# A change to a kernel

A Trainium2 kernel in raw Bass. Each change is traced through the code before it is run; then its result is given, and at the end why.

## The inputs

From the reference program:

~~~python
D_MODEL = 1024
BATCH = 1
SEQ = 256
DEPTH = 2
GRID_W = 64
CTX_LEN = 256
N_MIXERS = 2
HEAD_DIM = 64
NORM_EPS = 1e-6
ATTN_SCALE = HEAD_DIM ** -0.5
A_HEADS = 16
A_KV_HEADS = 4
A_GROUP = A_HEADS // A_KV_HEADS
A_WIDTH = A_HEADS * HEAD_DIM
A_KV_WIDTH = A_KV_HEADS * HEAD_DIM
A_IN = 2 * A_WIDTH + 2 * A_KV_WIDTH
ROPE_THETA = 10000.0
ROPE_AXIS_DIM = HEAD_DIM // 2
ROPE_HALF = ROPE_AXIS_DIM // 2
Q_BLOCK = 128
B_HEADS = 16
B_WIDTH = B_HEADS * HEAD_DIM
B_IN = 4 * B_WIDTH
WIN_R = 8
WIN_C = 16
N_A_LAYERS = (DEPTH + N_MIXERS - 1) // N_MIXERS
N_B_LAYERS = DEPTH // N_MIXERS
N_HEADS = 16
HEAD_DIM_2 = D_MODEL // N_HEADS
MOBA_BLOCK = 256
MOBA_TOPK = 3
N_BUCKETS = 32
MAX_DISTANCE = 128
D_FF = 2816
N_EXPERTS = 8
TOP_K = 2
D_FF_EXPERT = 3584
N_DENSE = (DEPTH + 1) // 2
N_MOE = DEPTH // 2
RMS_EPS = 1e-6
NEG_BIG = -1e30
_drawn_inputs = setup_inputs
def setup_inputs(seed=0):
    out = dict(first_inputs(seed))
    for name, value in second_inputs(seed + 1).items():
        if name != "x":
            out[name + "_2"] = value
    return out
def setup_inputs(seed=0):
    import zlib
    import numpy as np
    out = dict(_drawn_inputs(seed))
    spreads = {}
    factors = {'norm_g': 8.0,
     'a_q_norm_g': 4.456,
     'a_k_norm_g': 8.0,
     'b_rpb': 34.095,
     'final_norm_2': 7.937}
    for name, (base, spread) in spreads.items():
        noise = np.random.default_rng([zlib.crc32(name.encode()), seed]).standard_normal(out[name].shape)
        drawn = base * np.exp(spread * noise) if base else spread * noise
        out[name] = __import__('jax').numpy.asarray(drawn.astype(out[name].dtype))
    for name, factor in factors.items():
        out[name] = (out[name] * factor).astype(out[name].dtype)
    return out
~~~

## The kernel

This version passes the check below. Parts that the changes do not touch are left out, as marked.

~~~python
from contextlib import ExitStack
import numpy as np
import concourse.bass as bass
from concourse import mybir
ALU = mybir.AluOpType
ACT = mybir.ActivationFunctionType
AX = mybir.AxisListType
F32 = mybir.dt.float32
F32R = mybir.dt.float32r
I32 = mybir.dt.int32
U32 = mybir.dt.uint32
P = 128
D = 1024
CH = D // P
TOK = 256
TT = TOK // P
# ... lines 17 to 19 left out
GRID_W = 64
GROWS = TOK // GRID_W
RPB_R, RPB_C = 15, 31
BUCKETS = 32
FF = 2816
EXP, FE = 8, 3584
# ... lines 26 to 28 left out
MODS = [(0, (0, 2)), (0, (1, 3)), (0, (4, 5)), (1, (0, 2)), (1, (1, 3)), (1, (4, 5))]
# ... lines 30 to 33 left out
TILE = 32
WIDE, NARROW = 3, 2
RANK_AT = [0, 4, 1, 2, 5, 3, 6, 7]
FIRST_VISITS = [WIDE, NARROW, WIDE, WIDE, NARROW, WIDE]
WIDE_RANKS = 4
SLOTS = WIDE * TILE
# ... lines 40 to 43 left out
PASSES = [(0, 512), (4 * 512, 384)]
# ... lines 45 to 50 left out
V_NORM, V_BMOD, V_MIX, V_FFN, V_C, V_FINAL = 0, 16, 64, 80, 96, 112
NVEC = 120
def shape_constants():
    f = np.float32
    tok = np.arange(TOK)
# ... lines 56 to 85 left out
def build(nc, A, out):
    scratch = nc.dram_tensor("t5_rows", [HEADS, T5W], F32, kind="Internal").ap()
# ... lines 88 to 210 left out
    PIECES = [(2, 1, 1), (2, 2, 2), (2, 2, 1), (2, 2, 1), (1, 1, 0), (2, 0, 0)]
    OUT_PAIRS = {6: ([(0, 0), (0, 1)], [(1, 0), (1, 1)], [(2, 0), (2, 1)]), 7: ([(3, 0), (3, 1)], [(4, 0)], []),
                 8: ([(5, 0)], [], []), 9: ([(4, 1), (5, 1), (6, 0), (6, 1)], [], []), 10: ([(7, 0), (7, 1)], [], [])}
    def fill(st, j, part=None):
# ... lines 215 to 218 left out
        first = sum(sum(c) for c in PIECES[:j])
# ... lines 220 to 252 left out
    with top:
        semaphores = {}
        def sem(name):
            if name not in semaphores:
                semaphores[name] = top.enter_context(nc.semaphore(name))
            return semaphores[name]
        def sb(name, shape, dt=F32, ctx=top):
            return ctx.enter_context(nc.sbuf_tensor(name, shape, dt))
        bank = [top.enter_context(nc.psum_tensor(f"bank{i}", [P, 512], F32)) for i in range(8)]
        xs = sb("xs", [P, 2 * TT, D])
# ... lines 263 to 266 left out
        eye = ident[:, 0:P]
        vec_t = sb("vec_t", [P, NVEC])
        ones = sb("ones", [P, TOK])
        mix_gain = sb("mix_gain", [P, CH])
        stat = sb("stat", [P, 16])
# ... lines 272 to 275 left out
        gate_b = sb("gate_b", [P, 2, D])
# ... lines 277 to 342 left out
        act_f = sb("act_f", [P, WIDE, 512])
        xe = sb("xe", [P, CH, SLOTS])
        act_s = sb("act_s", [P, WIDE, 512])
        act_t = sb("act_t", [P, WIDE * FE // 4])
        y_row = sb("y_row", [P, WIDE, D // 4])
        pick = sb("pick", [P, TT, SLOTS])
        pick_g = sb("pick_g", [P, TT, WIDE * P])
        pick_gt = sb("pick_gt", [P, WIDE, TOK])
        current = sb("current", [P, 6])
# ... lines 352 to 358 left out
        facts = sb("facts", [P, 6, EXP])
# ... lines 360 to 373 left out
        over_base = sb("over_base", [P, MAXOVER])
        over_tmp = sb("over_tmp", [P, MAXOVER, OVERS * EXP])
        ids_f = sb("ids_f", [P, 16])
        ids = sb("ids", [P, 16], I32)
        token_h = xs[:, TT:2 * TT, :]
# ... lines 379 to 394 stand in the diff
            s = n % RING
            if s < 3:
                return ring_t[:, (1, 2, 0)[s], :]
            if s < 7:
                return ring_h[:, s - 3, :]
# ... lines 400 to 402 left out
        visit_units = [(kind, p, c) for p in range(2) for kind in (1, 3) for c in range(CH)]
        hidden_rows = []
        for p, (first, width) in enumerate(PASSES):
            chunks = 4 * width // P
            each = [2] * CH if p == 0 else [2, 1] * (CH // 2)
            for j in range(CH):
                visit_units.append((2, p, j))
                hidden_rows.append((first // P + sum(each[:j]), each[j]))
        NV = len(visit_units)
        def hidden_chunks(p, j):
# ... lines 413 to 427 stand in the diff
            return act_t[:, c:c + width]
        def result_bank(t, last=False):
            if last:
                return bank[6 + t][:, 0:TOK]
# ... lines 432 to 464 left out
        x_used = sem("expert_unit_used")
# ... lines 466 to 521 left out
        def reached(st, role, n):
            stages = list(signals[role])
            return stage_sem[role], sum(signals[role][s] for s in stages[:stages.index(st)]) + n
# ... lines 525 to 557 left out
        rows_turned = [q for q in range(len(MODS)) if MODS[q][1] != (4, 5)]
# ... lines 559 to 563 left out
        def ff_banks(g):
            first = (g - group_at["ff"]) % 2 * 2
# ... lines 566 to 585 left out
        def _(sp):
# ... lines 587 to 597 left out
            def load_near_bias(heads):
                rpb = A["b_rpb"].tensor
                for h in heads:
# ... lines 601 to 603 left out
                    for t in range(TT):
                        for half in range(2):
                            r = 2 * t + 1 - half
                            src = bass.AP(rpb, h * RPB_R * RPB_C + (7 - r) * RPB_C + 15 - (GRID_W - 1),
                                          [[1, GRID_W], [RPB_C, GROWS], [1, GRID_W]])
                            dst = near_bias(h)[half * GRID_W:(half + 1) * GRID_W, t, :]
                            sp.dma_start(dst.rearrange("p (r c) -> p r c", r=GROWS), src)\
                              .then_inc(sem(f"near_landed_{h % NEAR_RING}"), 16)
            def load_t5_bias():
                sp.wait_ge(sem("t5_rows_stored"), 16)
                for h in range(HEADS):
                    for t, c0, n, dst in t5_bias(h):
                        src = bass.AP(scratch.tensor, h * T5W + P * (1 - t), [[1, P], [1, n]])
# ... lines 617 to 633 stand in the diff
                if n == 2:
                    for tokens, src in ((slice(0, TT), A["x"]), (slice(TT, 2 * TT), A["ctx"])):
                        sp.dma_start(xs[:, tokens, :], src[0].rearrange("(t p) d -> p t d", p=P)).then_inc(sem("x_landed"), 16)
                if n == step_unit("b_in", 5, 0):
                    sp.wait_ge(*reached("n1", "transposed", CH))
# ... lines 639 to 675 left out
            for t in range(TT):
                sp.dma_start(out[0, t * P:(t + 1) * P, :], xs[:, TT + t, :]).then_inc(sem("stored"), 16)
            sp.wait_ge(sem("stored"), 16 * TT)
        @block.scalar
        def _(act):
            state = {"split": 0}
            def load(dst, src, name, n=16):
                act.dma_start(dst, src).then_inc(sem(name), n)
# ... lines 684 to 700 left out
            def split(upto):
                while state["split"] < min(upto, NS):
# ... lines 703 to 709 left out
                    nc.scalar.activation(w_hi[:, split_slot(m), :], raw_unit(m), ACT.Copy).then_inc(hi_ready, 1)
# ... lines 711 to 718 left out
            nc.scalar.activation(prob[0:HEADS, 0, 0:TOK], bank[7][0:HEADS, 0:TOK], ACT.Copy).then_inc(sem("t5_copied"), 1)
# ... lines 720 to 722 left out
            def keep_mod_row(q):
                l, blocks = MODS[q]
                wait_used(act, unit_at[f"mod{l}", blocks[1], 1])
                if q in rows_turned[1:]:
                    act.wait_ge(sem("mod_turned"), rows_turned.index(q))
                if q == 5:
                    act.wait_ge(sem("gate_spread"), 4)
                nc.scalar.activation(mod_row_of(q)[:], mod_bank(q)[:], ACT.Copy).then_inc(sem("mod_row_ready"), 1)
            def norm_squares(st, tiles, x_done):
                for t in range(tiles):
# ... lines 733 to 735 left out
                    nc.scalar.activation(prob[:, 1:3, :].rearrange("p a n -> p (a n)"), xs[:, t, :], ACT.Square,
                                         accum_out=stat[:, t:t + 1]).then_inc(stage_sem["squares"], 1)
            def norm(st, tiles, x_done, read_before, midway=None):
# ... lines 739 to 743 left out
                for c in range(CH):
# ... lines 745 to 759 left out
                    nc.scalar.activation(h_hi[:, c, 0:tiles * P], work[:, c % 2, 0:tiles * P], ACT.Copy).then_inc(stage_sem["h_hi"], 1)
            def late_norm(st, read_before):
# ... lines 762 to 765 left out
                for c in range(CH):
                    act.wait_ge(*reached(st, "transposed", c + 1))
                    nc.scalar.activation(h_hi[:, c, 0:TOK], late_turned(c), ACT.Copy, scale=late_gain(st, c)).then_inc(stage_sem["h_hi"], 1)
            def row_squares(st, src, x_done, sums):
                for t in range(TT):
                    act.wait_ge(*x_done)
                    act.wait_ge(*reached(st, "squares", t))
                    nc.scalar.activation(prob[:, 1:3, :].rearrange("p a n -> p (a n)"), src(t), ACT.Square,
                                         accum_out=stat[:, sums + t:sums + t + 1]).then_inc(stage_sem["squares"], 1)
# ... lines 775 to 798 left out
            def attention_by_two(st):
                ends, n = group_ends(st), len(plans[st])
                for j in range(n // 2 + 6):
                    if 0 < j < n // 2:
                        exponentials(st, j)
                    for u in (2 * j - 4, 2 * j - 3):
# ... lines 805 to 809 left out
                        nc.scalar.activation(prob_t_slot(u), bank[T_BANK[st][u % 2]][:], ACT.Copy).then_inc(stage_sem["prob_t"], 1)
                    u = 2 * (j - 5) + 1
                    if u in ends:
                        p = ends[u]
                        act.wait_ge(*reached(st, "gated", p + 1))
                        nc.scalar.activation(attended(0, st, p), gated_half(p), ACT.Copy).then_inc(stage_sem["out_hi"], 1)
# ... lines 816 to 825 left out
            def attention_b(evac):
                plan = plans["b"]
                for j in range(B_ROUNDS + 3):
# ... lines 829 to 831 left out
                    for u, i in ((2 * j - 2, 2 * j), (2 * j - 1, 2 * j + 1)):
                        if 0 <= u < len(plan):
# ... lines 834 to 836 left out
                            nc.scalar.activation(prob_t_slot(u), bank[T_BANK["b"][0]][:], ACT.Copy).then_inc(stage_sem["prob_t"], 1)
# ... lines 838 to 840 left out
                    if j % 2 and 0 <= (j - 3) // 2 < PAIRS:
                        p = (j - 3) // 2
                        act.wait_ge(*reached("b", "gated", p + 1))
                        nc.scalar.activation(attended(0, "b", p), gated_half(p), ACT.Copy).then_inc(stage_sem["out_hi"], 1)
            def attention_filled(st, evac):
# ... lines 846 to 851 left out
                for j in range(PAIRS + 3):
                    units_now = (2 * j, 2 * j + 1) if j < PAIRS else ()
                    evacuate_part(j - 1, 2)
                    if st == "s":
# ... lines 856 to 858 left out
                        for i in units_now:
                            act.wait_ge(sem("s_abs"), i + 1)
                            nc.scalar.activation(softplus_slot(i), softplus_slot(i), ACT.Exp, scale=-1.0).then_inc(sem("s_exp_abs"), 1)
# ... lines 862 to 873 left out
                    if 0 <= j - 2 < PAIRS:
                        act.wait_ge(*reached(st, "gated", j - 1))
                        nc.scalar.activation(attended(0, st, j - 2), gated_half(j - 2), ACT.Copy).then_inc(stage_sem["out_hi"], 1)
# ... lines 877 to 911 left out
            def turn_a(cb):
                mods("a_in", cb)
                if 1 <= cb <= 3:
                    for tt in range(4):
                        j = 4 * (cb - 1) + tt
                        act.wait_ge(sem("a_qk_turned"), j + 1)
                        src = bank[4 + j % 3][:].rearrange("p (c t) -> p c t", c=4)
# ... lines 919 to 976 left out
            for j in range(HF):
# ... lines 978 to 986 left out
                nc.scalar.activation(hid_hi[:, j % 2, :], hid_f[:, j % 2, :], ACT.Copy).then_inc(sem("ff_hid_hi"), 1)
# ... lines 988 to 990 left out
            row_squares("n4", lambda t: xs[:, t, :], late_x("n4", 1), 0)
# ... lines 992 to 994 left out
            def squares(st, tiles, x_done, scratch):
                for t in range(tiles):
                    act.wait_ge(*x_done(t))
                    if t:
                        act.wait_ge(*reached(st, "squares", t))
                    nc.scalar.activation(scratch(t), xs[:, t, :], ACT.Square, accum_out=stat[:, t:t + 1]).then_inc(stage_sem["squares"], 1)
            for n, (half, t) in enumerate(((0, 0), (0, 1), (1, 0))):
# ... lines 1002 to 1021 stand in the diff
                    width = PASSES[p][1]
                    act.wait_ge(x_used, v * NV + 2 * CH * p + CH)
# ... lines 1024 to 1051 stand in the diff
                else:
                    for t in range(groups):
                        ins = nc.scalar.activation(y_row[:, t, :], result_bank(t), ACT.Copy)
                    ins.then_inc(sem("y_ready"), 1)
            for v, groups in enumerate(FIRST_VISITS):
                visit(v, groups, (FIRST_VISITS + [NARROW])[v + 1], groups)
            act.wait_ge(sem("routed"), 1)
            last_visit = act.value_load(ids[0:1, 15:16], min_val=EXP - 1, max_val=VISITS - 1)
            with act.Fori(len(FIRST_VISITS), last_visit) as v:
                visit(v, NARROW, NARROW, WIDE)
            with act.Fori(last_visit, last_visit + 1) as v:
                visit(v, NARROW, 0, NARROW)
            squares("n6", TT, lambda t: (sem("x_added"), 4 * t + 4), lambda t: xs[:, TT + t, :])
            act.wait_ge(sem("y_gained"), 1)
            act.wait_ge(*reached("n6", "root", 1))
            nc.scalar.activation(xs[:, TT, :], xs[:, 0, :], ACT.Copy, scale=stat[:, 8:9]).then_inc(sem("y_done"), 1)
        @block.vector
        def _(dve):
# ... lines 1070 to 1101 left out
            nc.vector.tensor_copy(vec_t[:], bank[6][:, 0:NVEC]).then_inc(sem("vec_t_ready"), 1)
# ... lines 1103 to 1123 left out
            def add_mod_bias(q):
                l, blocks = MODS[q]
                dve.wait_ge(sem("mod_turned"), rows_turned.index(q) + 1)
                turned = mod_bank(q)[:, 0:16].rearrange("p (c s w) -> p s c w", s=2, w=2)
# ... lines 1128 to 1142 left out
            def roots(st, tiles):
                dve.wait_ge(*reached(st, "squares", tiles))
                v, r = stat[:, 4:4 + tiles], stat[:, 8:8 + tiles]
                nc.vector.tensor_scalar(v, stat[:, 0:tiles], 1.0 / D, EPS, ALU.mult, ALU.add).then_inc(stage_sem["mean"], 1)
                dve.wait_ge(*reached(st, "root", 1))
                return r
            def norm_diag(st, tiles):
                r = roots(st, tiles)
                for t in range(tiles):
                    nc.vector.tensor_scalar(diag[:, t, :], eye, r[:, t:t + 1], None, ALU.mult).then_inc(stage_sem["diag"], 1)
# ... lines 1153 to 1157 left out
            def late_diag(st):
                for t in range(TT):
                    nc.vector.tensor_scalar(diag[:, t, :], eye, late_root(st)[:, t:t + 1], None, ALU.mult).then_inc(stage_sem["diag"], 1)
# ... lines 1161 to 1164 left out
            def evacuate_qk(name, pos, i, flip):
# ... lines 1166 to 1172 left out
                else:
                    turn = (lambda ap: by_tile(ap)[:, :, ::-1]) if flip else by_tile
                    ins = nc.vector.scalar_tensor_tensor(by_tile(q_2[:, c, :]), turn(b), HD ** -0.5, turn(root_row), ALU.mult, ALU.mult)
                ins.then_inc(emptied["dve"], 1)
            def norm(st, tiles, scale, shift, read_before, midway=None, early=None):
# ... lines 1178 to 1183 left out
                width = tiles * P
                shared = shift is not None
                def rest(c):
# ... lines 1187 to 1189 left out
                    nc.vector.tensor_tensor(h_lo[:, c, 0:width], work[:, c % 2, 0:width],
                                            h_hi[:, c, 0:width].bitcast(F32), ALU.subtract).then_inc(stage_sem["h_lo"], 1)
# ... lines 1192 to 1416 left out
            for cb in range(5):
# ... lines 1418 to 1426 left out
                for tt in range(4):
                    j = 4 * cb + tt
                    sq, qn = prob_t[:, 0, 0:w], work[:, 0, 0:w]
                    src = prob[:, j % 3, 0:w]
# ... lines 1431 to 1446 left out
                    kind = 0 if cb < 2 else 1
# ... lines 1448 to 1490 left out
            for t in range(TT):
                nc.vector.tensor_tensor(gained(t), xs[:, t, :], gate_b[:, 1, :], ALU.mult).then_inc(sem("f1_gained"), 1)
# ... lines 1493 to 1497 left out
            nc.vector.tensor_scalar(stat[:, 6:8], stat[:, 6:8], EPS, None, ALU.add).then_inc(stage_sem["mean"], 1)
            dve.wait_ge(*reached("n2", "root", 1))
# ... lines 1500 to 1503 left out
            for pos in range(2):
                for i in range(4):
                    evacuate_qk("qkv0", pos, i, False)
                if pos == 0:
                    split(at["qkv0"] + 6)
                    dve.wait_ge(sem("f1_gained"), 2)
                    for t in range(TT):
                        nc.vector.tensor_scalar(xs[:, t, :], gained(t), r[:, t:t + 1], None, ALU.mult).then_inc(sem("f1_x_done"), 1)
# ... lines 1512 to 1580 left out
            then(nc.vector.tensor_scalar(narrow_number, route[:, P:P + SLOTS], float(MORE), -1e4, ALU.is_ge, ALU.mult), "dve_step")
            then(nc.vector.tensor_tensor(narrow_number, narrow_number, route[:, P:P + SLOTS], ALU.add), "dve_step")
            nc.vector.tensor_tensor(router_w[:], router_w[:], vec_t[:, V_FFN + CH:V_FFN + 2 * CH].unsqueeze(2).broadcast_to([P, CH, EXP]),
                                    ALU.mult).then_inc(sem("router_ready"), 1)
            attention_filled("m", unflip_copy)
            split(NS)
            residual("o1", "o1", 2, None)
            dve.wait_ge(*x_done_in("o1"))
# ... lines 1589 to 1604 stand in the diff
            link(ins)
            for t in range(TT):
                ins = nc.vector.max(best[:, t, :], logit[:, t, :])
            link(ins)
            for t in range(TT):
                ins = nc.vector.max_index(best_i[:, t, :], best[:, t, :], logit[:, t, :])
            link(ins)
            link(nc.vector.tensor_copy(best_f[:], best_i[:, :, 0:2]))
            link(nc.vector.tensor_tensor(hot[:], count.unsqueeze(1).unsqueeze(1).broadcast_to([P, TT, 2, EXP]),
# ... lines 1614 to 1634 stand in the diff
            by_over = lambda ap: ap.unsqueeze(1).broadcast_to([P, OVERS, EXP])
            by_extra = lambda ap: ap.unsqueeze(1).broadcast_to([P, MAXOVER, OVERS * EXP])
            link(nc.vector.tensor_copy(amount[:], bank[7][:, 448:448 + EXP]))
            link(nc.vector.scalar_tensor_tensor(key[:], amount[:], float(EXP), route[:, R_TIE:R_TIE + EXP], ALU.mult, ALU.add))
            link(nc.vector.tensor_tensor(rank_tmp[:], by_rank(key[:]), key[:].unsqueeze(2).broadcast_to([P, EXP, EXP]), ALU.is_gt))
            link(nc.vector.tensor_reduce(rank[:], rank_tmp[:], AX.X, ALU.add))
            link(nc.vector.tensor_scalar(key[:], rank[:], float(WIDE_RANKS) - 0.5, float(MORE - SLOTS), ALU.is_gt, ALU.mult))
            link(nc.vector.tensor_tensor(over_from[:], by_over(key[:]), route[:, R_FROM:R_EXPERT].rearrange("p (k e) -> p k e", k=OVERS), ALU.add))
            link(nc.vector.tensor_tensor(over[:], by_over(amount[:]), over_from[:], ALU.is_gt))
            link(nc.vector.tensor_tensor_scan(flat(over_upto[:]), ones[:, 0:OVERS * EXP], flat(over[:]), 0.0, ALU.mult, ALU.add))
            link(nc.vector.tensor_tensor(over_at[:], over_upto[:], over[:], ALU.subtract))
# ... lines 1646 to 1668 left out
            def picks(v):
                nc.vector.tensor_scalar(current[:], visits[:, bass.ds(v, 1), :].rearrange("p a q -> p (a q)"), 0.0, None, ALU.add)\
                  .then_inc(sem("current_ready"), 1)
                dve.wait_ge(sem("current_ready"), v)
                for t in range(TT):
                    ins = nc.vector.tensor_scalar(pick[:, t, :], slot_number, current[:, t:t + 1], current[:, 2 + t:3 + t],
                                                  ALU.is_equal, ALU.mult)
                ins.then_inc(sem("pick_ready"), 1)
            def visit(v, groups, following, picked):
                last = following == 0
                def gated(p):
# ... lines 1680 to 1688 stand in the diff
                        x = xs[:, 0:TT, b * TOK:(b + 1) * TOK]
                        y = bank[COMBINE_BANKS[b]][:, 0:TT * TOK].rearrange("p (t n) -> p t n", t=TT)
                        nc.vector.tensor_tensor(x, x, y, ALU.add).then_inc(sem("y_added"), 1)
                gated(0)
                now = current if not isinstance(v, int) or v else visits[:, 0, :]
                for t in range(TT):
                    dst = pick_g[:, t, 0:picked * P].rearrange("p (a b s) -> p a b s", a=picked, b=4)
                    own = slot_number if groups == WIDE else narrow_number
                    src = own[:, 0:picked * TILE].rearrange("p (a s) -> p a s", a=picked).unsqueeze(2)
                    ins = nc.vector.tensor_scalar(dst, src.broadcast_to([P, picked, 4, TILE]), now[:, t:t + 1], now[:, 4 + t:5 + t],
                                                  ALU.is_equal, ALU.mult)
                ins.then_inc(sem("pick_g_ready"), 1)
                if not last:
                    dve.wait_ge(sem("pick_g_ready"), v + 1)
# ... lines 1703 to 1712 stand in the diff
                    nc.vector.tensor_copy(y_row[:, t, :], result_bank(t, True)).then_inc(sem("last_y_ready_dve"), 1)
                for t in range(TT):
                    for b in range(4):
                        dve.wait_ge(sem("x_combined"), 4 * t + b + 1)
                        x = xs[:, t, b * TOK:(b + 1) * TOK]
                        nc.vector.tensor_tensor(x, x, bank[4 * t + b][:, 0:TOK], ALU.add).then_inc(sem("x_added"), 1)
            for v, groups in enumerate(FIRST_VISITS):
                visit(v, groups, (FIRST_VISITS + [NARROW])[v + 1], groups)
# ... lines 1721 to 1727 left out
            def gain_row(t):
                dve.wait_ge(*reached("n6", "squares", t + 1))
                nc.vector.tensor_tensor(xs[:, t, :], xs[:, t, :], gate_b[:, 1, :], ALU.mult).then_inc(sem("y_gained"), 1)
            gain_row(0)
            dve.wait_ge(*reached("n6", "squares", TT))
            nc.vector.tensor_scalar(stat[:, 4:4 + TT], stat[:, 0:TT], 1.0 / D, EPS, ALU.mult, ALU.add).then_inc(stage_sem["mean"], 1)
            gain_row(1)
            dve.wait_ge(*reached("n6", "root", 1))
            dve.wait_ge(sem("y_gained"), 2)
            nc.vector.tensor_scalar(xs[:, TT + 1, :], xs[:, 1, :], stat[:, 9:10], None, ALU.mult).then_inc(sem("y_done"), 1)
        @block.gpsimd
        def _(pool):
            def root(st, tiles):
                pool.wait_ge(*reached(st, "mean", 1))
                c = TT if st == "n2" else 0
                nc.gpsimd.tensor_tensor(stat[:, 8 + c:8 + c + tiles], stat[:, 4 + c:4 + c + tiles], minus_half[:, 0:tiles], ALU.pow)\
                  .then_inc(stage_sem["root"], 1)
# ... lines 1745 to 1751 left out
            for w in range(2):
                pool.dma_start(gate_b[:, w, :], bass.AP(A["b_mod"].tensor, 2 * D, [[0, P], [1, D]])).then_inc(sem("gate_bias_landed"), 16)
            pool.wait_ge(sem("a_x_done"), 8)
            pool.dma_start(gate_b[:, 0, :], bass.AP(A["b_mod"].tensor, 5 * D, [[0, P], [1, D]])).then_inc(sem("gate_bias_1_landed"), 16)
# ... lines 1756 to 1769 left out
            pool.dma_start(gate_b[:, 0, :], bass.AP(A["ffn_norm_2"].tensor, D, [[0, P], [1, D]])).then_inc(sem("ffn_gain_landed"), 16)
            pool.dma_start(gate_b[:, 1, :], bass.AP(A["final_norm_2"].tensor, 0, [[0, P], [1, D]])).then_inc(sem("last_gain_landed"), 16)
            pool.dma_start(route[:], A["route"]).then_inc(sem("route_landed"), 16)
# ... lines 1773 to 1784 left out
            pool.wait_ge(sem("pick_ready"), 1)
# ... lines 1786 to 1788 left out
            nc.gpsimd.tensor_tensor(facts[:, 4:6, :], facts[:, 4:6, :], hot_gate[:], ALU.add).then_inc(sem("gates_ready"), 1)
            root("n6", TT)
        @block.tensor
        def _(pe):
# ... lines 1793 to 1798 left out
            nc.tensor.transpose(bank[6][:, 0:NVEC], work[0:NVEC, 0, 0:P], eye[0:NVEC, 0:NVEC]).then_inc(sem("vec_turned"), 1)
# ... lines 1800 to 1868 left out
            def half_group(name, pos, half, i, form, first=None, by_chunk=None):
                m = step_unit(name, pos, half)
                if i == 0:
                    pe.wait_ge(lo_ready, splits_before(m + 1))
                    if first:
                        pe.wait_ge(*first)
# ... lines 1875 to 1940 left out
            def out_pair(st, p, cb):
# ... lines 1942 to 1951 left out
                for t in range(TT):
                    tok = slice(t * P, (t + 1) * P)
# ... lines 1954 to 2028 left out
            def attention_b():
                plan = plans["b"]
                values = group_at["b_in"] + sum(blocks_of["b_in"][:7])
                def turn(u):
                    pe.wait_ge(*reached("b", "prob", u + 1))
                    if u:
                        pe.wait_ge(*reached("b", "prob_t", u))
                    for k in range(4):
                        last = nc.tensor.transpose(bank[T_BANK["b"][0]][:, k * P:(k + 1) * P], prob_slot(u)[:, k * P:(k + 1) * P], eye)
                    last.then_inc(stage_sem["prob_turned"], 1)
# ... lines 2039 to 2068 left out
            def attention_filled(st):
# ... lines 2070 to 2079 left out
                def turn(u):
                    pe.wait_ge(*reached(st, "prob", u + 1))
                    if u:
                        pe.wait_ge(*reached(st, "prob_t", u))
                    source = weight_slot(u) if st == "s" else prob_slot(u)
                    for c in range(T5W // P):
                        last = nc.tensor.transpose(bank[T_BANK[st][0]][:, c * P:(c + 1) * P], source[:, c * P:(c + 1) * P], eye)
                    last.then_inc(stage_sem["prob_turned"], 1)
                def weighted_sums(p):
# ... lines 2089 to 2094 left out
                    chunks = [(t, k0 // P + c, c0 + c * P, c == 0, c == nk // P - 1)
# ... lines 2096 to 2203 left out
            def ff_out(j):
# ... lines 2205 to 2208 left out
                for half in range(2):
                    for t in range(TT):
                        for c in range(2):
                            tok = slice(c * TOK + t * P, c * TOK + (t + 1) * P)
# ... lines 2213 to 2261 left out
            ins.then_inc(sem("logits"), 1)
            pe.wait_ge(sem("chosen"), 1)
            before, every = route[:, 0:P], ones[:, 0:P]
            nc.tensor.matmul(bank[1][:, 0:TT * EXP], before, facts[:, 2:4, :].rearrange("p t e -> p (t e)"), start=True, stop=False)
            nc.tensor.matmul(bank[1][:, EXP:TT * EXP], every, facts[:, 2, :], start=False, stop=True).then_inc(sem("slots"), 1)
# ... lines 2267 to 2300 stand in the diff
                    for t in range(picked):
# ... lines 2302 to 2313 stand in the diff
                        for t in range(before):
                            for b in range(4):
                                part = slice(b * TILE, (b + 1) * TILE)
                                ins = nc.tensor.matmul(bank[COMBINE_BANKS[b]][:, tok * TOK:(tok + 1) * TOK],
                                                       pick_gt[part, t, tok * P:(tok + 1) * P], y_row[part, t, :],
                                                       start=tok == 0 and t == 0, stop=tok == TT - 1 and t == before - 1)
                    ins.then_inc(sem("y_combined"), 1)
                for n, (kind, p, c) in enumerate(visit_units):
                    if n == 2 and (not isinstance(v, int) or v):
# ... lines 2323 to 2345 stand in the diff
                    w = ring_slot(n)
                    if kind == 2:
                        for i, (q, local) in enumerate(hidden_chunks(p, c)):
                            for t in range(groups):
                                for b in range(4):
                                    ins = nc.tensor.matmul(result_bank(t, last)[b * TILE:(b + 1) * TILE, :], turned_hidden(p, local, t),
                                                           w[:, i * D + b * TOK:i * D + (b + 1) * TOK],
                                                           start=q == 0 and (last or t % 2 == 0), stop=q == FE // P - 1 and (last or t in (1, 2)))
                    else:
                        width = PASSES[p][1]
# ... lines 2356 to 2386 left out
def kernel(**inputs):
# ... lines 2388 to 2392 left out
    A = {k: nc.dram_tensor("in_" + k, a.shape, mybir.dt.from_np(a.dtype), kind="ExternalInput").ap() for k, a in arrays.items()}
# ... lines 2394 to 2397 left out
~~~

## The check

Each version is built for the chip and then run in the instruction-level simulator with its race detector on. The run must end, and the outputs must be finite and agree with the reference within bounds. A version can fail by a data race, a semaphore race, a deadlock, NaN or inf, wrong values, a read of memory that it has not written, or a refusal by the build. The simulator fills memory that was never written with NaN and refuses most reads of bytes that still belong to an earlier tile.

## Change 1, to the kernel above

~~~diff
--- before.py
+++ after.py
@@ -379,16 +379,9 @@
         narrow_number = ident[:, K_NEGS:K_NEGS + SLOTS]
         sb("gap_before_ring_t", [P, 1622])
         ring_t = sb("ring_t", [P, 3, UW])
-        FIRST_BANKS = (6, 7, 2, 5)
-        def picked_rows(t):
-            return act_s[:, t, 0:TOK]
         def turned_rows(t):
-            return bank[0][:, 0:TOK] if t == 0 else bank[1][:, (t - 1) * TOK:t * TOK]
-        def keep_turned_rows(t):
-            return (xe[:, :, t * TILE:(t + 1) * TILE].rearrange("p (b k) s -> p b k s", b=4),
-                    turned_rows(t).rearrange("p (k b s) -> p b k s", k=2, b=4))
-        def expert_gain(c):
-            return vec_t[:, V_FFN + CH + c:V_FFN + CH + c + 1]
+            return (xe[:, :, t * TILE:(t + 1) * TILE],
+                    bank[t][:, 0:TOK].rearrange("p (i c) -> p c i", c=CH))
         def turned_token(t, half):
             return act_t[:, (2 * t + half) * 512:(2 * t + half + 1) * 512]
         def ring_slot(n):
@@ -413,15 +406,10 @@
             q0, n = hidden_rows[CH * p + j]
             return [(q, q - PASSES[p][0] // P) for q in range(q0, q0 + n)]
         def turned_hidden(p, q, t):
-            first, width = PASSES[p]
-            g, k = divmod(q, width // P)
-            c = WIDE * PASSES[0][1] * p + t * width + k * P + g * TILE
-            return act_t[:, c:c + TILE]
-        def hidden_columns(p, k):
-            pair = k // 2 * 2 * P
-            if pair + 2 * P > PASSES[p][1]:
-                return slice(pair, pair + P)
-            return slice(pair + k % 2, pair + 2 * P, 2)
+            return hidden_place(p, t)[:, q * TILE:(q + 1) * TILE]
+        def block_columns(p, t):
+            width = PASSES[p][1]
+            return act_f[:, t, 0:width].rearrange("p (i k) -> p k i", k=width // TILE)
         def hidden_place(p, t):
             width = PASSES[p][1]
             c = WIDE * PASSES[0][1] * p + t * width
@@ -617,17 +605,17 @@
                         sp.dma_start(dst, src).then_inc(sem("t5_bias_landed"), 16)
             def load_expert_unit(n, e):
                 kind, p, c = visit_units[n]
+                first, width = PASSES[p][0], 4 * PASSES[p][1]
                 if kind == 2:
                     q, chunks = hidden_rows[CH * p + c]
-                    src = A["e_w2_2"][0, e, q * P:(q + chunks) * P, :]
-                    width = chunks * D
+                    src, begin = A["e_w2_2"][0, e, first:first + width, :], q - first // P
+                    rows_each = width // P
                 else:
-                    first, width = PASSES[p][0], 4 * PASSES[p][1]
-                    src = A["e_w1_2" if kind == 1 else "e_w3_2"][0, e, c * P:(c + 1) * P, first:first + width]
-                if kind == 2:
-                    src = src.rearrange("a (p c) n -> p (a c) n", p=P) if len(src.shape) == 3 else src.rearrange("(p c) n -> p c n", p=P)
-                else:
-                    src = src.rearrange("a (c p) n -> p (a c) n", p=P) if len(src.shape) == 3 else src.rearrange("(c p) n -> p c n", p=P)
+                    src, begin, chunks = A["e_w1_2" if kind == 1 else "e_w3_2"][0, e, :, first:first + width], c, 1
+                    rows_each = CH
+                src = src.rearrange("a (p c) n -> p (a c) n" if len(src.shape) == 3 else "(p c) n -> p c n", c=rows_each)
+                src = src[:, begin:begin + chunks, :]
+                width = chunks * (D if kind == 2 else width)
                 dst = ring_slot(n)[:, 0:width].rearrange("p (c n) -> p c n", c=src.shape[1])
                 sp.dma_start(dst, src).then_inc(x_landed[n % RING], 16)
             for n in range(NS):
@@ -1002,20 +990,14 @@
                 act.wait_ge(sem("n5_turned"), n + 1)
                 nc.scalar.activation(turned_token(t, half), bank[4 + 2 * t + half][:], ACT.Copy).then_inc(sem("n5_turned_kept"), 1)
             squares("n5", TT, lambda t: x_done_in("o1", t), lambda t: prob[:, 0:2, :].rearrange("p a n -> p (a n)"))
+            act.wait_ge(*reached("n5", "root", 1))
+            for t in range(TT):
+                act.wait_ge(sem("n5_gained"), t + 1)
+                nc.scalar.activation(xs[:, TT + t, :], xs[:, TT + t, :], ACT.Copy, scale=stat[:, 8 + t:9 + t]).then_inc(sem("n5_h_ready"), 1)
             act.wait_ge(sem("chosen"), 2)
-            act.wait_ge(*reached("n5", "root", 1))
             for t in range(TT):
                 last = nc.scalar.activation(gates[:, t, 1:2], gates[:, t, 0:1], ACT.Exp, scale=stat[:, 8 + t:9 + t])
             last.then_inc(sem("gap_exp"), 1)
-            act.wait_ge(sem("n5_h_ready"), TT)
-            for t in range(TT):
-                nc.scalar.activation(xs[:, TT + t, :], xs[:, TT + t, :], ACT.Copy, scale=stat[:, 8 + t:9 + t]).then_inc(sem("n5_h_ready"), 1)
-            for b in (0, 2):
-                act.wait_ge(sem("first_x_gathered"), b + 1)
-                for c in (2 * b, 2 * b + 1):
-                    last = nc.scalar.activation(xe[:, c, :], bank[FIRST_BANKS[b]][:, c % 2 * SLOTS:(c % 2 + 1) * SLOTS], ACT.Copy,
-                                                scale=expert_gain(c))
-            last.then_inc(sem("xe_ready_act"), 1)
             def visit(v, groups, following, picked):
                 last = following == 0
                 def silu(p):
@@ -1024,28 +1006,12 @@
                     for t in range(groups):
                         ins = nc.scalar.activation(act_s[:, t, 0:width], bank[t][:, 0:width], ACT.Silu)
                     ins.then_inc(sem("act_s_ready"), 1)
-                def turned(p):
-                    width = PASSES[p][1]
-                    act.wait_ge(sem("x_turned"), v * 2 + p + 1)
-                    for t in range(groups):
-                        ins = nc.scalar.activation(hidden_place(p, t), bank[3 + t][:, 0:width], ACT.Copy)
-                    ins.then_inc(sem("act_t_ready"), 1)
                 silu(0)
-                turned(0)
                 silu(1)
-                turned(1)
                 act.wait_ge(sem("pick_turned"), v + 1)
                 for t in range(picked):
                     ins = nc.scalar.activation(pick_gt[:, t, :], bank[t][:, 0:TOK], ACT.Copy)
                 ins.then_inc(sem("pick_gt_ready"), 1)
-                if not last:
-                    act.wait_ge(sem("rows_picked"), v + 1)
-                    act.wait_ge(sem("act_f_ready"), v * 2 + 2)
-                    for t in range(following):
-                        ins = nc.scalar.activation(picked_rows(t), bank[t][:, 0:TOK], ACT.Copy)
-                    ins.then_inc(sem("rows_kept"), 1)
-                    act.wait_ge(sem("rows_turned"), v + 1)
-                    nc.scalar.activation(*keep_turned_rows(0), ACT.Copy).then_inc(sem("xe_ready_act"), 1)
                 act.wait_ge(x_used, v * NV + NV)
                 if last:
                     nc.scalar.activation(y_row[:, 0, :], result_bank(0, True), ACT.Copy).then_inc(sem("last_y_ready_act"), 1)
@@ -1589,16 +1555,15 @@
             def link(ins):
                 then(ins, "dve_step")
             count = route[:, P:P + EXP]
-            r = stat[:, 8:8 + TT]
             nc.vector.memset(visits[:], 0.0)
             link(nc.vector.memset(ids_f[:], 0.0))
             dve.wait_ge(sem("n5_turned"), 4)
             nc.vector.tensor_copy(turned_token(1, 1), bank[7][:]).then_inc(sem("n5_turned_kept_last"), 1)
             dve.wait_ge(sem("ffn_gain_landed"), 16)
-            nc.vector.tensor_tensor(xs[:, TT, :], xs[:, 0, :], gate_b[:, 0, :], ALU.mult).then_inc(sem("n5_h_ready"), 1)
+            nc.vector.tensor_tensor(xs[:, TT, :], xs[:, 0, :], gate_b[:, 0, :], ALU.mult).then_inc(sem("n5_gained"), 1)
             dve.wait_ge(*reached("n5", "squares", TT))
             nc.vector.tensor_scalar(stat[:, 4:4 + TT], stat[:, 0:TT], 1.0 / D, EPS, ALU.mult, ALU.add).then_inc(stage_sem["mean"], 1)
-            nc.vector.tensor_tensor(xs[:, TT + 1, :], xs[:, 1, :], gate_b[:, 0, :], ALU.mult).then_inc(sem("n5_h_ready"), 1)
+            nc.vector.tensor_tensor(xs[:, TT + 1, :], xs[:, 1, :], gate_b[:, 0, :], ALU.mult).then_inc(sem("n5_gained"), 1)
             dve.wait_ge(sem("logits"), 1)
             for t in range(TT):
                 ins = nc.vector.tensor_copy(logit[:, t, :], bank[3 * (1 - t)][:, 0:EXP])
@@ -1614,21 +1579,17 @@
                                          best_f[:].unsqueeze(3).broadcast_to([P, TT, 2, EXP]), ALU.is_equal))
             nc.vector.tensor_tensor(facts[:, 2:4, :], hot[:, :, 0, :], hot[:, :, 1, :], ALU.add).then_inc(sem("chosen"), 1)
             nc.vector.tensor_tensor(gates[:, :, 0], best[:, :, 1], best[:, :, 0], ALU.subtract).then_inc(sem("chosen"), 1)
-            dve.wait_ge(*reached("n5", "root", 1))
             dve.wait_ge(sem("chosen"), 1)
-            link(nc.vector.tensor_tensor(current[:, 0:TT], facts[:, 2:4, 0], r, ALU.mult))
             dve.wait_ge(sem("slots"), 1)
             link(nc.vector.tensor_copy(facts[:, 0:TT, :].rearrange("p t e -> p (t e)"), bank[1][:, 0:TT * EXP]))
             slot_number = route[:, P:P + SLOTS]
             for t in range(TT):
-                ins = nc.vector.tensor_scalar(pick[:, t, :], slot_number, facts[:, t, 0:1], current[:, t:t + 1], ALU.is_equal, ALU.mult)
+                ins = nc.vector.tensor_scalar(pick[:, t, :], slot_number, facts[:, t, 0:1], facts[:, TT + t, 0:1], ALU.is_equal, ALU.mult)
             ins.then_inc(sem("pick_ready"), 1)
-            for b in (1, 3):
-                dve.wait_ge(sem("first_x_gathered"), b + 1)
-                for c in (2 * b, 2 * b + 1):
-                    ins = nc.vector.tensor_scalar(xe[:, c, :], bank[FIRST_BANKS[b]][:, c % 2 * SLOTS:(c % 2 + 1) * SLOTS], expert_gain(c), None,
-                                                  ALU.mult)
-            ins.then_inc(sem("xe_ready_dve"), 1)
+            for t in range(FIRST_VISITS[0]):
+                dve.wait_ge(sem("first_rows_picked"), t + 1)
+                ins = nc.vector.transpose(*turned_rows(t))
+            ins.then_inc(sem("xe_ready"), 1)
             dve.wait_ge(sem("slots"), 2)
             flat = lambda ap: ap.rearrange("p k e -> p (k e)")
             by_rank = lambda ap: ap.unsqueeze(1).broadcast_to([P, EXP, EXP])
@@ -1680,9 +1641,16 @@
                     width = PASSES[p][1]
                     dve.wait_ge(x_used, v * NV + 2 * CH * (p + 1))
                     dve.wait_ge(sem("act_s_ready"), v * 2 + p + 1)
+                    if p:
+                        dve.wait_ge(sem("act_t_ready"), v * 2 + p)
                     for t in range(groups):
                         ins = nc.vector.tensor_tensor(act_f[:, t, 0:width], act_s[:, t, 0:width], bank[3 + t][:, 0:width], ALU.mult)
                     ins.then_inc(sem("act_f_ready"), 1)
+                    dve.wait_ge(sem("act_f_ready"), v * 2 + p + 1)
+                    for t in range(groups):
+                        out = hidden_place(p, t).rearrange("p (k s) -> p k s", s=TILE)
+                        ins = nc.vector.transpose(out, block_columns(p, t))
+                    ins.then_inc(sem("act_t_ready"), 1)
                 if not isinstance(v, int) or v:
                     dve.wait_ge(sem("y_combined"), v)
                     for b in range(4):
@@ -1703,10 +1671,10 @@
                     picks(v + 1)
                 gated(1)
                 if not last:
-                    dve.wait_ge(sem("rows_turned"), v + 1)
-                    for t in range(1, following):
-                        ins = nc.vector.tensor_copy(*keep_turned_rows(t))
-                    ins.then_inc(sem("xe_ready_dve"), 1)
+                    dve.wait_ge(sem("rows_picked"), v + 1)
+                    for t in range(following):
+                        ins = nc.vector.transpose(*turned_rows(t))
+                    ins.then_inc(sem("xe_ready"), 1)
                     return
                 dve.wait_ge(x_used, v * NV + NV)
                 for t in range(1, groups):
@@ -2267,34 +2235,24 @@
             amounts = bank[7][:, 448:448 + EXP]
             nc.tensor.matmul(amounts, every, facts[:, 2, :], start=True, stop=False)
             nc.tensor.matmul(amounts, every, facts[:, 3, :], start=False, stop=True).then_inc(sem("slots"), 1)
-            def first_gather():
-                pe.wait_ge(sem("pick_ready"), 1)
-                for b in range(4):
-                    for c in (2 * b, 2 * b + 1):
-                        for t in range(TT):
-                            ins = nc.tensor.matmul(bank[FIRST_BANKS[b]][:, c % 2 * SLOTS:(c % 2 + 1) * SLOTS], xs[:, t, c * P:(c + 1) * P], pick[:, t, :],
-                                                   start=t == 0, stop=t == TT - 1)
-                    ins.then_inc(sem("first_x_gathered"), 1)
-            first_gather()
+            def rows_of(t):
+                for tok in range(TT):
+                    for b in range(4):
+                        ins = nc.tensor.matmul(bank[t][b * TILE:(b + 1) * TILE, 0:TOK], pick[:, tok, t * TILE:(t + 1) * TILE],
+                                               token_h[:, tok, b * TOK:(b + 1) * TOK], start=tok == 0, stop=tok == TT - 1)
+                return ins
+            pe.wait_ge(sem("pick_ready"), 1)
+            pe.wait_ge(sem("n5_h_ready"), TT)
+            for t in range(FIRST_VISITS[0]):
+                rows_of(t).then_inc(sem("first_rows_picked"), 1)
             def visit(v, groups, following, picked):
                 last = following == 0
                 def pick_rows():
                     pe.wait_ge(sem("pick_ready"), v + 2)
                     pe.wait_ge(sem("pick_gt_ready"), v + 1)
-                    if isinstance(v, int) and v == 0:
-                        pe.wait_ge(sem("n5_h_ready"), 2 * TT)
                     for t in range(following):
-                        for tok in range(TT):
-                            for b in range(4):
-                                ins = nc.tensor.matmul(bank[t][b * TILE:(b + 1) * TILE, 0:TOK], pick[:, tok, t * TILE:(t + 1) * TILE],
-                                                       token_h[:, tok, b * TOK:(b + 1) * TOK], start=tok == 0, stop=tok == TT - 1)
+                        ins = rows_of(t)
                     ins.then_inc(sem("rows_picked"), 1)
-                def turn_rows():
-                    pe.wait_ge(sem("rows_kept"), v + 1)
-                    for t in range(following):
-                        for k in range(2):
-                            ins = nc.tensor.transpose(turned_rows(t)[:, k * P:(k + 1) * P], picked_rows(t)[:, k * P:(k + 1) * P], eye)
-                    ins.then_inc(sem("rows_turned"), 1)
                 def turn_picks():
                     pe.wait_ge(sem("pick_g_ready"), v + 1)
                     pe.wait_ge(sem("act_s_ready"), v * 2 + 2)
@@ -2302,12 +2260,6 @@
                         for tok in range(TT):
                             ins = nc.tensor.transpose(bank[t][:, tok * P:(tok + 1) * P], pick_g[:, tok, t * P:(t + 1) * P], eye)
                     ins.then_inc(sem("pick_turned"), 1)
-                def turn(p):
-                    pe.wait_ge(sem("act_f_ready"), v * 2 + p + 1)
-                    for t in range(groups):
-                        for k in range(PASSES[p][1] // P):
-                            ins = nc.tensor.transpose(bank[3 + t][:, k * P:(k + 1) * P], act_f[:, t, hidden_columns(p, k)], eye)
-                    ins.then_inc(sem("x_turned"), 1)
                 def combine(before):
                     pe.wait_ge(sem("y_ready"), v)
                     for tok in range(TT):
@@ -2323,23 +2275,16 @@
                         combine(FIRST_VISITS[v - 1] if isinstance(v, int) else WIDE)
                     if n == CH and (not isinstance(v, int) or v):
                         pe.wait_ge(sem("y_added"), v * 4)
-                    if n == 2 * CH + 3:
-                        turn(0)
-                    if n == 4 * CH + 3:
-                        turn(1)
                     if n == 4 * CH + 5:
                         turn_picks()
                     if n == 5 * CH + 2 and not last:
                         pick_rows()
-                    if n == 5 * CH + 4 and not last:
-                        turn_rows()
                     if (kind, p, c) == (1, 0, 0):
-                        pe.wait_ge(sem("xe_ready_act"), v + 1)
-                        pe.wait_ge(sem("xe_ready_dve"), v + 1)
+                        pe.wait_ge(sem("xe_ready"), v + 1)
                     if (kind, p, c) == (1, 1, 0):
                         pe.wait_ge(sem("act_s_ready"), v * 2 + 1)
                     if (kind, p, c) == (3, 1, 0):
-                        pe.wait_ge(sem("act_t_ready"), v * 2 + 1)
+                        pe.wait_ge(sem("act_f_ready"), v * 2 + 1)
                     if kind == 2 and c == 0:
                         pe.wait_ge(sem("act_t_ready"), v * 2 + p + 1)
                     pe.wait_ge(x_landed[n % RING], v * (16 * NV // RING) + 16 * (n // RING + 1 + (n % RING < NFIRST)))
~~~

### Trace

1. Diff, hunk by hunk.
 - Helpers: FIRST_BANKS, picked_rows, keep_turned_rows and expert_gain go; turned_rows(t) becomes an (xe, bank[t]) pair; turned_hidden indexes hidden_place; block_columns is new over act_f.
 - load_expert_unit: e_w1/e_w3/e_w2 rows are taken as "(p c)".
 - ACT preamble: the scaling of xs[:, TT+t] moves earlier and waits on n5_gained; the xe copies go.
 - ACT visit: turned(p), the picked_rows copies and the xe copy go.
 - DVE preamble: n5_gained is new, pick uses facts[:, TT+t, 0:1], transposes of bank 0..2 into xe.
 - DVE gated: a wait on act_t_ready for p=1, a self-wait on act_f_ready, transposes act_f -> act_t.
 - DVE visit end: waits rows_picked, transposes into xe.
 - PE: first_gather becomes rows_of; turn and turn_rows go; the waits on xe_ready and act_f_ready change.

2. Does the weight permutation agree with xe? rows_of puts slot s, features b*256..b*256+255, on partition 32b+s. The view "p (i c) -> p c i" with c=8 gives element (c,i) = feature 256b+8i+c. A 32x32 block transpose per c puts it on partition 32b+i, column s. With p=32b+i the feature is 8p+c. The load of kind 1 and 3 uses "(p c) n" with c=CH=8, begin=c, chunks=1, so chunk c holds row 8p+c. They agree.

3. Does the hidden permutation agree? Pass 0: width 512, K=16; column 16i+k of quadrant b is hidden 512b+16i+k = 16p+k. Kind 2 has width 2048, rows_each=2048/128=16, so row 16p+k. Pass 1: width 384, K=12, feature 2048+384b+12i+k = 2048+12p+k; rows_each 1536/128=12, begin=q-16. Destination width is chunks*1024, or the row width for kinds 1 and 3. turned_hidden takes columns q*32..q*32+31 of a place of K*32=width columns. Agreement again, including the last chunk k=11.

4. Is the gain lost with expert_gain gone? The old gather read raw xs and applied r and the gain. The new one reads token_h = xs[:, TT:2*TT], which is xs times gate_b[:, 0] (n5_gained 1, 2), then times stat[:, 8+t] on ACT (n5_h_ready 1, 2). pick carries the 0/1 from facts[:, 2+t, 0]. Same product. PE waits `n5_h_ready, TT` = 2, all ACT increments. Facts 2:4 are written before chosen 1, on which DVE waits. Closed.

5. First trip, banks: DVE reads bank 0 and bank 3 (logits) and bank 1 (slots) before pick_ready 1; PE waits pick_ready before rows_of. Bank 2 is not read in those lines; the old first gather wrote it after the same wait. PSUM is thus reached by PE only after the DVE reads; DVE waits first_rows_picked t+1 before reading bank[t]. Unit 0 rewrites banks 0..2 after xe_ready 1, incremented by the last transpose. Each transpose reads PSUM and writes fp32 SBUF, legal for VectorE.

6. xe and pick in a middle visit v: xe is rewritten by DVE after rows_picked v+1. visit_units are 32 of kinds 1 and 3, then 16 of kind 2, NV=48. pick_rows stands at n=42, after the last xe reader n=31; the Trainium skill's TensorE page says matmuls complete in program order. xe_ready is v+2 after the visit, and the next visit waits (v+1)+1. pick is overwritten by picks(v+1) after DVE passed rows_picked v (or first_rows_picked 3). No hazard.

7. act_f and act_t. gated(1) overwrites act_f after act_t_ready 2v+1, covering the transposes of pass 0. gated(0) of v+1 has no such wait, yet waits x_used 48(v+1)+16; PE issued those units after act_t_ready 2v+2 at (2,1,0). Ordered. act_t of pass 0 is rewritten after the same x_used, past all readers of visit v. PSUM banks 3..5 for pass 1: (3,1,0) now waits act_f_ready 2v+1, the increment of the multiplication that reads them; the transposes read SBUF only. Closed.

8. Waits that left with ACT's removed blocks. The old sequence was silu(0), turned(0), silu(1). turned(0) held `act.wait_ge(sem("x_turned"), v * 2 + p + 1)`, which PE raised only after `act_f_ready, v*2+1`. The new sequence is silu(0), silu(1) with nothing between. Question: what now keeps silu(1) from overwriting act_s while DVE's gated(0) still reads it? Both touch act_s[:, t, 0:384] for t in range(groups); gated(0) reads `act_s[:, t, 0:width]` with width 512.

9. Test for v=0. silu is whole on the page: width, `act.wait_ge(x_used, v * NV + 2 * CH * p + CH)`, the activations, the increment. silu(1) waits x_used 24, that is units 0..23: kind 1 and 3 of pass 0 and kind 1 of pass 1. gated(0) waits x_used 16 and act_s_ready 1, then runs three multiplications and raises act_f_ready to 1. PE's waits up to unit 23: xe_ready 1 at n=0, act_s_ready 1 at (1,1,0), n=16, and x_landed. The wait `act_f_ready, v*2+1` stands at (3,1,0), n=24, after the unit whose completion silu(1) needs. So x_used 24 can be reached with act_f_ready at 0.

10. Other paths from DVE's read to ACT? act_s_ready is ACT's own. SP's loads feed x_landed; the ring is reused on PE's unit consumption, and nothing printed ties it to act_f_ready. For v>0, y_combined and y_added (n=2, n=8) concern the previous visit; y_added waits at PE's n=8 and DVE's adds for this visit follow gated(0), but the wait is `y_added, v*4`, which counts 4 per visit from v=1 on: at visit v it is satisfied by the adds of visits 1..v, and the adds of visit v come after gated(0) in DVE's program.

11. Step 10 tightened: for v>=1, n=8's wait on y_added 4v would require DVE's adds of visit v, which stand after gated(0), while gated(0) itself waits x_used 48v+16. If that held, PE's n=8 would block on units that it has yet to issue. The adds stand textually under the `y_combined, v` block whose position relative to gated(0) is printed: the block with `x = xs[...]` comes inside visit before the call `gated(0)`. So the adds precede gated(0); no deadlock, and no ordering of gated(0)'s read before silu(1) either.

12. The same question at the next edge: silu(0) of v+1 waits x_used 48(v+1)+8, behind PE's act_t_ready 2v+2, thus behind gated(1). That edge is safe. Only silu(0) to silu(1) within a visit is open, on every visit from v=0.

13. Weighing: layouts, xe, pick, act_t and PSUM close. The open fault is ACT's write of act_s in silu(1) against DVE's read of act_s in gated(0), since the ordering went with turned(0). In time the three multiplications would probably finish during eight weight units, so values may survive, but no semaphore orders the two and the detector should report it in visit 0. The forecast is a data race in SBUF.

Verdict before the run: it fails with a data race (chance of passing: 6 in 100).

### Result

The version failed with a data race.

~~~text
RaceCondition: Single-core race (core 0)
WRITE(act_s) without proper synchronization with prior op READ(act_s) which is DVE instruction #1031, but this WRITE is only synchronized with DVE instructions through #1004.
Prior Instruction I-4894 : DVE TensorTensor wait:S[act_s_ready]>=1 out=[dt.float32@act_f_set:[[1536, 128], [1, 512]]] in=[dt.float32@act_s_set:[[1536, 128], [1, 512]], dt.float32@bank3_set:[[512, 128], [1, 512]]] op=AluOpType.mult 
Current Instruction I-2501 : ACT Activation wait:S[expert_unit_used]>=24 out=[dt.float32@act_s_set:[[1536, 128], [1, 384]]] in=[dt.float32@bank0_set:[[512, 128], [1, 384]], 0, 1, 0] func=ActivationFunctionType.Silu 
~~~

## Trying a fix

Steps 8, 9 and 13 of the trace found this fault. The message's WRITE is silu(1) of visit 0 behind `expert_unit_used` at 24, 384 columns wide; its READ is DVE #1031, a multiplication of gated(0), 512 wide. The repair must restore ACT's wait for gated(0).

~~~diff
--- before.py
+++ after.py
@@ -1008,4 +1008,5 @@
                     ins.then_inc(sem("act_s_ready"), 1)
                 silu(0)
+                act.wait_ge(sem("act_f_ready"), v * 2 + 1)
                 silu(1)
                 act.wait_ge(sem("pick_turned"), v + 1)
~~~

The last multiplication of gated(0) raises act_f_ready to 2v+1, so silu(1) now follows every read of act_s. The next increment, from gated(1), needs silu(1) first, so the count is not overrun. gated(0) needs only units up to 16 and silu(0), so no cycle of waits arises. The next silu(0) already follows gated(1) through act_t_ready and PE. What remains is a fault that the early stop hid, in the rows, the transposes or the values. Chance of passing: 85 in 100.

The patched version passed the check.

The run confirms the cure in the simulator; the patched version was not run on a chip. The patch gives up only the overlap of `silu(1)` with the multiplications of `gated(0)`, and DVE's transposes of pass 0 may still run beside it. The forecast's "gated(0) needs only units up to 16 and silu(0)" is incomplete: from visit 1 on, DVE first passes `dve.wait_ge(sem("y_combined"), v)`, whose PE and ACT work precedes `silu(1)`.

## Why change 1 failed

A count of used weight units orders `silu(1)` after VectorE's read only if PE waited, directly or through a chain of waits, for that read before one of those units. In the passing kernel it did: `turn(0)` at `n == 2 * CH + 3` = 19 waited for act_f_ready, and ACT's `turned(0)` added a second path. The Trainium skill's architecture page says engines run in parallel unless a semaphore stands between them and calls unsynced access a real hazard, so values could go wrong on a chip too; that was not run.

The trace in hindsight. The verdict before the run was right. Steps 8 and 9 decided it: the wait that left with `turned(0)`, and x_used 24 reachable with act_f_ready at 0. Step 10 is false where it says "DVE's adds for this visit follow gated(0)"; the y_combined block is in the body of `visit` before the call `gated(0)`, as step 11 ends by stating. Step 8 names the x_turned path; PE's own removed wait at n=19 closed the same edge through x_used. Step 13's "would probably finish" is a timing guess. With one added wait the patched version passes, which settles in the simulator the row permutations of steps 2 and 3 and the doubts closed in steps 4 to 7 and 12.

To carry over. When a change deletes waits, check each buffer that the remaining writes reuse, on whichever engine they run, and recount whether the counts they still wait on imply that every earlier reader has finished.
